# A change to a kernel

A Trainium2 kernel in Tile. Each change is traced through the code before it is run; then its result is given, and at the end why.

## The inputs

From the reference program:

~~~python
D_MODEL = 1024
BATCH = 1
SEQ = 512
DEPTH = 1
CHUNK = 64
D_MIX = D_MODEL
D_RNN = D_MIX // 2
RNN_BLOCKS = 8
RNN_BLOCK = D_RNN // RNN_BLOCKS
CONV_WIDTH = 4
RG_C = 8.0
N_HEADS = 8
HEAD_DIM = 64
D_ATTN = N_HEADS * HEAD_DIM
IDX_HEADS = 8
IDX_DIM = 64
TOPK_KEYS_MAX = 256
Q_BLOCK = 128
N_EXPERTS = 32
TOPK_EXPERTS = 4
D_FF = D_MODEL
SWIGLU_ALPHA = 1.702
SWIGLU_LIMIT = 7.0
MOE_BLOCK = 256
EPS = 1e-6
IN_SPLITS = [D_RNN, D_RNN, D_ATTN, D_ATTN, D_ATTN, IDX_HEADS * IDX_DIM, IDX_DIM, IDX_HEADS]
D_IN = sum(IN_SPLITS)
kernel_name = "hybrid_rglru_dsa_moe_adaln"
_drawn_inputs = setup_inputs
def setup_inputs(seed: int = 0) -> dict:
    key = jax.random.key(seed)
    ks = jax.random.split(key, 26)
    f32 = jnp.float32
    L = DEPTH
    def nrm(k, shape, scale):
        return jax.random.normal(k, shape, f32) * scale
    a_c = jax.random.uniform(ks[12], (L, D_RNN), f32, 0.81, 0.998)
    sig = a_c ** (1.0 / RG_C)
    return {
        "x": nrm(ks[0], (BATCH, SEQ, D_MODEL), 1.0),
        "c": nrm(ks[1], (BATCH, D_MODEL), 1.0),
        "w_ada": nrm(ks[2], (L, D_MODEL, 6 * D_MODEL), 0.5 * D_MODEL ** -0.5),
        "b_ada": nrm(ks[3], (L, 6 * D_MODEL), 0.02),
        "norm1_g": 1.0 + nrm(ks[4], (L, D_MODEL), 0.02),
        "w_in": nrm(ks[5], (L, D_MODEL, D_IN), D_MODEL ** -0.5),
        "conv_w": nrm(ks[6], (L, CONV_WIDTH, D_RNN), CONV_WIDTH ** -0.5),
        "conv_b": nrm(ks[7], (L, D_RNN), 0.02),
        "w_rg_a": nrm(ks[8], (L, RNN_BLOCKS, RNN_BLOCK, RNN_BLOCK), RNN_BLOCK ** -0.5),
        "b_rg_a": nrm(ks[9], (L, D_RNN), 0.02),
        "w_rg_x": nrm(ks[10], (L, RNN_BLOCKS, RNN_BLOCK, RNN_BLOCK), RNN_BLOCK ** -0.5),
        "b_rg_x": nrm(ks[11], (L, D_RNN), 0.02),
        "lru_lambda": jnp.log(sig) - jnp.log1p(-sig),
        "q_norm_g": 1.0 + nrm(ks[13], (L, HEAD_DIM), 0.02),
        "k_norm_g": 1.0 + nrm(ks[14], (L, HEAD_DIM), 0.02),
        "kidx_norm_g": 1.0 + nrm(ks[15], (L, IDX_DIM), 0.02),
        "rg_out_g": 1.0 + nrm(ks[16], (L, D_RNN), 0.02),
        "attn_out_g": 1.0 + nrm(ks[17], (L, D_ATTN), 0.02),
        "w_out": nrm(ks[18], (L, D_MIX, D_MODEL), D_MIX ** -0.5),
        "norm2_g": 1.0 + nrm(ks[19], (L, D_MODEL), 0.02),
        "w_router": nrm(ks[20], (L, D_MODEL, N_EXPERTS), D_MODEL ** -0.5),
        "b_router": nrm(ks[21], (L, N_EXPERTS), 0.01),
        "w1": nrm(ks[22], (L, N_EXPERTS, D_MODEL, 2 * D_FF), D_MODEL ** -0.5),
        "b1": nrm(ks[23], (L, N_EXPERTS, 2 * D_FF), 0.02),
        "w2": nrm(ks[24], (L, N_EXPERTS, D_FF, D_MODEL), D_FF ** -0.5),
        "b2": nrm(ks[25], (L, N_EXPERTS, D_MODEL), 0.02),
    }
def setup_inputs(seed=0):
    import zlib
    import numpy as np
    out = dict(_drawn_inputs(seed))
    spreads = {}
    factors = {'norm1_g': 3.487,
     'conv_b': 3.69,
     'b_rg_a': 8.0,
     'b_rg_x': 8.0,
     'q_norm_g': 8.0,
     'k_norm_g': 8.0,
     'kidx_norm_g': 4.812,
     'rg_out_g': 8.0,
     'attn_out_g': 8.0,
     'norm2_g': 3.954,
     'b_router': 7.618,
     'b1': 8.0,
     'b2': 43.744}
    for name, (base, spread) in spreads.items():
        noise = np.random.default_rng([zlib.crc32(name.encode()), seed]).standard_normal(out[name].shape)
        drawn = base * np.exp(spread * noise) if base else spread * noise
        out[name] = __import__('jax').numpy.asarray(drawn.astype(out[name].dtype))
    for name, factor in factors.items():
        out[name] = (out[name] * factor).astype(out[name].dtype)
    return out
~~~

## The kernel

This version passes the check below. Parts that the changes do not touch are left out, as marked.

~~~python
from contextlib import ExitStack
from functools import partial
import concourse.bass as bass
import concourse.tile as tile
from concourse import mybir
from concourse._compat import with_exitstack
F32 = mybir.dt.float32
F32R = mybir.dt.float32r
BF = mybir.dt.bfloat16
I32 = mybir.dt.int32
AF = mybir.ActivationFunctionType
OP = mybir.AluOpType
AX = mybir.AxisListType
PSUM = bass.MemoryType.PSUM
DRAM = bass.MemoryType.DRAM
S, D, H, HD, E, FF = 512, 1024, 8, 64, 32, 1024
NT = S // 128
KD = D // 128
EPS = 1e-6
NEG = -1.0e30
GONE = -3.0e38
LIMIT = 7.0
GLU_MAX = 6.9999532
CAP = 128
ARENA = 191
SLOT = 16
MAGIC = float(0x5F1FFFF9)
def at(ap, off, dims):
    return bass.AP(tensor=ap.tensor, offset=ap.offset + off, ap=dims)
@with_exitstack
def layer(ctx, tc, x, c, w_ada, b_ada, norm1_g, w_in, conv_w, conv_b, w_rg_a, b_rg_a, w_rg_x, b_rg_x,
# ... lines 32 to 34 left out
    V, A, T, G = nc.vector, nc.scalar, nc.tensor, nc.gpsimd
    dbg = dbg or {}
    def dump(name, t):
        if name in dbg:
            nc.gpsimd.dma_start(dbg[name], t)
    const = ctx.enter_context(tc.tile_pool(name="const", bufs=1))
    dram = ctx.enter_context(tc.tile_pool(name="dram", bufs=1, space=DRAM))
    psp = ctx.enter_context(tc.tile_pool(name="psp", bufs=1, space=PSUM))
    base = (nc.sbuf_usable_end - ARENA * 1024) // 1024 * 1024
    views = {}
    h2_d = dram.tile([S, D], F32, name="h2_d")
    mod_d = dram.tile([4, D], F32, name="mod_d")
    out_rows = out[0]
    bk = [psp.tile([128, 512], F32, name=f"bank{i}") for i in range(8)]
    turn = {}
    def bank(*which):
        n = turn[which] = turn.get(which, -1) + 1
        return bk[which[n % len(which)]]
    def mem(kb, *shape, dt=F32):
        n = 1
        for d in shape:
            n *= d
        key = (kb, n, dt)
        if key not in views:
            assert kb * 1024 % 32 == 0 and kb * 1024 + n * (2 if dt == BF else 4) <= nc.sbuf_usable_end - base
            views[key] = nc.alloc_sbuf_tensor_at(f"mem{len(views)}", [128, n], dt, offset=base + int(kb * 1024)).ap()
        v = views[key]
        if len(shape) > 1:
            names = "abcd"[:len(shape)]
            v = v.rearrange(f"p ({' '.join(names)}) -> p {' '.join(names)}", **dict(zip(names, shape)))
        return v
    def pair(kb, blocks, n, per, src):
        step = per * n / 256
        raw = [mem(kb + step * j, per, n) for j in range(blocks // per)]
        for j, t in enumerate(raw):
            src(t, slice(j * per, j * per + per))
        return raw, [mem(kb + step * j, per, n, dt=F32R) for j in range(blocks // per)]
    R = [SLOT * i for i in range(7)]
    hh, hl = mem(R[5], KD, S, dt=F32R), mem(R[6], KD, S, dt=F32R)
    qiT = mem(R[3], H, S, dt=F32R)
    zq, zk = mem(R[3], NT, 512), mem(R[3] + 8, NT, 512)
    yR, yB = mem(R[4], 4, S), mem(R[4] + 8, NT, 512)
    zv = mem(112, NT, 512)
# ... lines 78 to 85 left out
    rls = [mem(165.75 + 2 * j, S) for j in range(2)]
# ... lines 87 to 94 left out
    g1r = mem(157.75, D)
# ... lines 96 to 98 left out
    G.iota(jp, pattern=[[1, 128]], base=0, channel_multiplier=-1)
    ident = const.tile([128, 128], F32)
    V.tensor_scalar(ident, jp, 0.0, None, op0=OP.is_equal)
    later = const.tile([128, 128], BF)
    V.tensor_scalar(later, jp, 0.0, None, op0=OP.is_gt)
    onesb = const.tile([128, 128], BF)
    V.memset(onesb, 1.0)
    ones = const.tile([128, 32], F32)
    V.memset(ones, 1.0)
    slots = const.tile([128, 128], BF)
    G.iota(slots, pattern=[[1, 128]], base=0, channel_multiplier=0, allow_small_or_imprecise_dtypes=True)
    tok = const.tile([128, NT], F32)
    G.iota(tok, pattern=[[128, NT]], base=0, channel_multiplier=1, allow_small_or_imprecise_dtypes=True)
    fold = const.tile([128, E], F32)
# ... lines 113 to 115 left out
    def rstd_of(ss, n, name, t=None):
        if t is None:
            t = const.tile([128, 3, ss.shape[-1]], F32, name=name, tag=name, bufs=2)
        v, y, q = t[:, 0], t[:, 1], t[:, 2]
        V.tensor_scalar(v, ss, 1.0 / n, EPS, op0=OP.mult, op1=OP.add)
        yi = y.bitcast(I32)
        V.tensor_scalar(yi, v.bitcast(I32), 1, None, op0=OP.logical_shift_right)
        V.tensor_scalar(yi, yi, -1.0, MAGIC, op0=OP.mult, op1=OP.add)
        for a, b in ((0.703952253, 0.703952253 * 2.38924456), (0.5, 1.5), (0.5, 1.5)):
            V.scalar_tensor_tensor(q, y, -a, v, op0=OP.mult, op1=OP.mult)
            V.tensor_mul(q, q, y)
            V.scalar_tensor_tensor(y, q, b, y, op0=OP.add, op1=OP.mult)
        return y
    def hilo(hi, lo, src, sub=None):
        A.copy(hi, src)
        (sub or V).tensor_sub(lo, src, hi)
    def mm3(p, ah, al, bh, bl, k, n):
        T.matmul(p, ah, bh, start=(k == 0), stop=False)
        T.matmul(p, al, bh, start=False, stop=False)
        T.matmul(p, ah, bl, start=False, stop=(k == n - 1))
    for i in range(NT):
        nc.sync.dma_start(xn[:, i], x[0, i * 128:(i + 1) * 128, :])
    cc = const.tile([128, KD], F32)
    nc.scalar.dma_start(cc, at(c, 0, [[KD, 128], [1, KD]]))
# ... lines 140 to 142 left out
    for k in range(KD):
        nc.sync.dma_start(ada[k], wa_v[:, k, 0:2 * D])
    sv = mem(188, 128)[0:67]
    r0 = 0
# ... lines 147 to 155 left out
    def load_vki(t, ks):
        nc.sync.dma_start(t[:, :, 0:256], wi_v[:, ks, 2304:2560])
        nc.sync.dma_start(t[:, :, 256:328], wi_v[:, ks, 3072:3144])
    def load_in(kb, c0, n=512):
        return pair(kb, KD, n, 2, lambda t, ks: nc.sync.dma_start(t, wi_v[:, ks, c0:c0 + n]))
    def part_of(t, a, b):
        return [v[:, :, a:b] for v in t[0]], [v[:, :, a:b] for v in t[1]]
    ss = const.tile([128, NT], F32)
    for i in range(NT):
        A.activation(mem(R[0] + 4 * i, D), xn[:, i, :], AF.Square, accum_out=ss[:, i:i + 1])
    w_vki = pair(R[2], KD, 328, 2, load_vki)
    w_qi = load_in(R[0], 2560)
    w_xr = load_in(R[1], 0)
    rs1 = rstd_of(ss, D, "rs1")
    for i in range(NT):
        V.tensor_scalar(xn[:, i, :], xn[:, i, :], rs1[:, i:i + 1], None, op0=OP.mult)
    svt = const.tile([128, 67], F32)
# ... lines 173 to 176 left out
    cs = const.tile([128, KD], F32)
    A.activation(cs, cc, AF.Tanh, scale=0.5)
    V.scalar_tensor_tensor(cs, cs, 1.0, cc, op0=OP.add, op1=OP.mult)
    V.tensor_scalar(cs32, cs[:, :, None].to_broadcast([128, KD, 32]), 0.5, None, op0=OP.mult)
    xT = [mem(112 + 2 * k, S) for k in range(4)] + [mem(131.375 + 2 * k, S) for k in range(4)]
    pa = bank(6)
    for k in range(KD):
# ... lines 184 to 187 left out
        for i in range(NT):
            T.transpose(p[:, i * 128:(i + 1) * 128], xn[:, i, k * 128:(k + 1) * 128], ident)
        (A.copy if k % 2 else V.tensor_copy)(xT[k], p)
    ada1 = mem(184.75, 512)
    V.tensor_copy(ada1, pa)
# ... lines 193 to 195 left out
    A1 = const.tile([128, KD], F32)
    B1 = const.tile([128, KD], F32)
    for o, b, m in ((A1, 0, 64), (B1, 1, 0)):
        V.tensor_add(o.rearrange("p (g j) -> p g j", g=2), pt[:, :, m:m + 64:32].rearrange("p j g -> p g j"),
                     bcols[:, b, :].rearrange("p (g j) -> p g j", g=2))
    V.scalar_tensor_tensor(A1, A1, 1.0, bcols[:, 2, :], op0=OP.add, op1=OP.mult)
    for k in range(KD):
        h = mem(176.75 + 2 * (k % 4), S)
        (G if k % 2 else V).tensor_scalar(h, xT[k], A1[:, k:k + 1], B1[:, k:k + 1], op0=OP.mult, op1=OP.add)
        A.activation(hh[:, k, :], xT[k], AF.Identity, scale=A1[:, k:k + 1], bias=B1[:, k:k + 1])
        V.tensor_sub(hl[:, k, :], h, hh[:, k, :])
    V.tensor_scalar(svt[:, 20:28], svt[:, 20:28], 0.5, None, op0=OP.mult)
    cw = lambda j, b: svt[:, j * 4 + b:j * 4 + b + 1]
    cb = lambda b: svt[:, 16 + b:17 + b]
    bra = lambda b: svt[:, 20 + b:21 + b]
    brx = lambda b: svt[:, 24 + b:25 + b]
    grg = lambda b: svt[:, 32 + b:33 + b]
    gat = lambda b: svt[:, 36 + b:37 + b]
    gq, gk, gki = svt[:, 40:41], svt[:, 41:42], svt[:, 42:43]
    coef = const.tile([128, 4], F32)
    A.activation(coef, svt[:, 28:32], AF.Exp, scale=-1.0)
    A.activation(coef, coef, AF.Ln, bias=1.0)
    V.tensor_scalar(coef, coef, -4.0, None, op0=OP.mult)
    npiece = [0]
    def split_in(raw, low, sub=None):
        npiece[0] += 1
        hi = mem(whi_at[(npiece[0] + 1) % 2], KD, raw[0].shape[2], dt=F32R)
        for q in range(4):
            hilo(hi[:, 2 * q:2 * q + 2], low[q], raw[q], sub)
        return hi, lambda k: low[k // 2][:, k % 2]
    def tok_piece(t, evac, sub=None):
        n = t[0][0].shape[2]
        hi, lo = split_in(*t, sub)
        for i in range(NT):
            p = bank(0, 1)
            sl = slice(i * 128, (i + 1) * 128)
            for k in range(KD):
                mm3(p[:, :n], hh[:, k, sl], hl[:, k, sl], hi[:, k, :], lo(k), k, KD)
            evac(i, p)
    def ch_piece(t, evac, b0, sub=None):
        hi, lo = split_in(*t, sub)
        for b in range(2):
            p = bank(0, 1)
            sl = slice(b * 128, (b + 1) * 128)
            for k in range(KD):
                mm3(p, hi[:, k, sl], lo(k)[:, sl], hh[:, k, :], hl[:, k, :], k, KD)
            evac(b0 + b, p)
    def halves(piece, t, evac, sub=None):
        for a in range(2):
            piece(part_of(t, 256 * a, 256 * a + 256), *evac(a), sub)
    def ev_vki(i, p):
        A.copy(zv[:, i, 256:512], p[:, 0:256])
        A.copy(kiwi[:, i, :], p[:, 256:328])
    def ev_tok(z, c0):
        return lambda i, p: A.copy(z[:, i, c0:c0 + 256], p[:, :256])
    def ev_qi(b, p):
        a, o = 2 * b, 2 * b + 1
        A.copy(qiT[0:64, a, :], p[0:64])
        V.tensor_sub(qiT[64:128, a, :], p[0:64], qiT[0:64, a, :])
        A.copy(qiT[64:128, o, :], p[64:128])
        V.tensor_sub(qiT[0:64, o, :], p[64:128], qiT[64:128, o, :])
    def ev_xr(b, p):
        A.copy(xrp[:, b, 3:], p)
    def ev_xg(b, p):
        A.copy(gx[:, b, :], p)
    hi, lo = split_in(*w_vki, G)
    ps = [bk[j] for j in (0, 1, 4, 5)]
    for third in range(2):
        for k in range(KD):
            for i in range(NT):
                sl = slice(i * 128, (i + 1) * 128)
                if third:
                    T.matmul(ps[i][:, :328], hh[:, k, sl], lo(k), start=False, stop=(k == KD - 1))
                else:
                    T.matmul(ps[i][:, :328], hh[:, k, sl], hi[:, k, :], start=(k == 0), stop=False)
                    T.matmul(ps[i][:, :328], hl[:, k, sl], hi[:, k, :], start=False, stop=False)
    for i in range(NT):
        ev_vki(i, ps[i])
    halves(ch_piece, w_qi, lambda a: (ev_qi, 2 * a))
    ssk = const.tile([128, NT], F32)
    for i in range(NT):
        A.activation(rls[0][:, 0:HD], kiwi[:, i, 0:HD], AF.Square, accum_out=ssk[:, i:i + 1])
    rki = rstd_of(ssk, HD, "rs1")
    p = bank(4, 5)
    for i in range(NT):
        kd = kds.rearrange("p (i a d) -> p i a d", i=NT, a=2)[:, i]
        V.tensor_scalar(kd, kiwi[:, i, None, 0:HD].to_broadcast([128, 2, HD]), rki[:, i:i + 1], None, op0=OP.mult)
        T.transpose(p[:, i * 128:(i + 1) * 128], kd.rearrange("p a b -> p (a b)"), ident)
    A.activation(kih, p, AF.Copy, scale=gki)
    V.scalar_tensor_tensor(kil, p, gki, kih, op0=OP.mult, op1=OP.subtract)
    wis = const.tile([128, NT, H], F32)
    V.tensor_scalar(wis, kiwi[:, :, HD:], float(8 ** -0.5), None, op0=OP.mult)
    rl_n = [0]
    def scores(i):
        n = 128 * (i + 1)
        sc = mask[i]
        for h in range(H):
# ... lines 293 to 296 left out
            rl_n[0] += 1
            rl = rls[rl_n[0] % 2]
            A.activation(rl[:, :n], p[:, :n], AF.Relu, scale=float(HD ** -0.5))
            if h == 0:
                V.tensor_scalar(sc[:, :n], rl[:, :n], wis[:, i, 0:1], None, op0=OP.mult)
            else:
                V.scalar_tensor_tensor(sc[:, :n], rl[:, :n], wis[:, i, h:h + 1], sc[:, :n], op0=OP.mult, op1=OP.add)
        V.memset(sc[0:64, n - 64:n], NEG)
    m8s = [[const.tile([128, 8], F32, name=f"m8{i}{j}") for j in range(2)] for i in range(1, NT)]
    def select(i, r):
        sc, m8 = mask[i], m8s[i - 1][r % 2]
        V.max(m8, sc)
        V.match_replace(sc, m8, sc, GONE)
        if r == 15:
            V.tensor_scalar(sc, sc, 0.5 * GONE, NEG, op0=OP.is_gt, op1=OP.mult)
# ... lines 312 to 314 left out
    def load_bd():
        G.memset(bd, 0.0)
        for g, w in enumerate((w_rg_a, w_rg_x)):
            for s in range(2):
                nc.sync.dma_start(bd[s * 64:(s + 1) * 64, g, :, s * 64:(s + 1) * 64],
                                    w[0, s::2].rearrange("b i j -> i b j"))
    rg_u, rg_m = mem(174.75, 4, S), mem(182.75, 4, S)
    def rg_in(b):
        u, m, a = rg_u[:, b], rg_m[:, b], xrp[:, b, 3:]
        A.activation(u, xrp[:, b, 0:S], AF.Identity, scale=cw(0, b), bias=cb(b))
        for j in range(1, 4):
            V.scalar_tensor_tensor(u, xrp[:, b, j:j + S], cw(j, b), u, op0=OP.mult, op1=OP.add)
        pr, pi = bank(4, 5), bank(4, 5)
        T.matmul(pr, bd[:, 0, b, :], u, start=True, stop=True)
        T.matmul(pi, bd[:, 1, b, :], u, start=True, stop=True)
        A.activation(m, pr, AF.Tanh, scale=0.5, bias=bra(b))
        A.activation(pi, pi, AF.Tanh, scale=0.5, bias=brx(b))
        V.scalar_tensor_tensor(u, pi, 1.0, u, op0=OP.add, op1=OP.mult)
        A.activation(a, m, AF.Exp, scale=coef[:, b:b + 1], bias=coef[:, b:b + 1])
        A.activation(m, m, AF.Tanh, scale=coef[:, b:b + 1], bias=coef[:, b:b + 1])
        A.activation(pr, a, AF.Square)
        V.scalar_tensor_tensor(m, pr, 1.0, m, op0=OP.add, op1=OP.mult)
    def rg_out():
        A.activation(rg_m, rg_m, AF.Sqrt, scale=-0.25)
        A.activation(gx, gx, AF.Gelu_apprx_tanh)
        for b in range(4):
            G.tensor_mul(rg_u[:, b], rg_u[:, b], rg_m[:, b])
            V.tensor_tensor_scan(yR[:, b], xrp[:, b, 3:], rg_u[:, b], 0.0, OP.mult, OP.add)
            G.tensor_mul(yR[:, b], gx[:, b], yR[:, b])
    nld = [0]
    ats = (174.75, 182.75), (R[3], R[3] + 8, 157.75)
    def modulate(st):
        va, vb = ((2, 4), (3, 5))[st]
        brow, rowf, n2row = [mem(R[4] + 2 * j, 512) for j in range(3)]
        for u, v in enumerate((va, vb)):
            nc.sync.dma_start(brow[64 * u:64 * u + 64, :], at(b_ada, v * D, [[512, 2], [0, 32], [1, 512]]))
        if st == 0:
            nc.sync.dma_start(n2row[64:128, :], at(norm2_g, 0, [[512, 2], [0, 32], [1, 512]]))
        p = bank(7)
        for k in range(KD):
            nld[0] += 1
            t = mem(ats[st][nld[0] % len(ats[st])], 2, D)
            nc.sync.dma_start(t, wa_v[:, k].rearrange("p (v n) -> p v n", v=6)[:, va:vb + 1:vb - va])
            for g in range(4):
                T.matmul(p[32 * g:32 * g + 32, :], cs32[:, k, :], t[:, g // 2, 512 * (g % 2):512 * (g % 2) + 512],
                         start=(k == 0), stop=(k == KD - 1))
        V.tensor_add(rowf, p, brow)
        if st == 0:
            V.scalar_tensor_tensor(rowf[64:128, :], rowf[64:128, :], 1.0, n2row[64:128, :], op0=OP.add, op1=OP.mult)
        nc.sync.dma_start(mod_d[2 * st:2 * st + 2, :].rearrange("v (h n) -> (v h) n", h=2), rowf[0:128:32, :])
    for i in range(1, NT):
        scores(i)
    modulate(0)
    for r in range(16):
        select(1, r)
    G.memset(xrp[:, :, 0:3], 0.0)
    load_bd()
    w_xg = load_in(R[2], 512)
    halves(ch_piece, w_xr, lambda a: (ev_xr, 2 * a), G)
    w_k = load_in(R[0], 1536)
    modulate(1)
    for b in range(4):
        rg_in(b)
    halves(ch_piece, w_xg, lambda a: (ev_xg, 2 * a), G)
    rg_out()
    w_v = load_in(R[1], 2048, 256)
    dump("gx", gx)
    dump("xr", xrp)
    dump("yR", yR)
    def norm_heads(z, name, kb, tmp):
        sa = const.tile([128, NT * H], F32, name="sa" + name)
        for i in range(NT):
            sq = tmp[i % 2].rearrange("p (h d) -> p h d", h=H)
            A.activation(sq, z[:, i].rearrange("p (h d) -> p h d", h=H), AF.Square)
            V.reduce_sum(sa[:, i * H:(i + 1) * H], sq, axis=AX.X)
        return rstd_of(sa, HD, name, mem(kb, 3, NT * H)).rearrange("p (i h) -> p i h", i=NT)
    def prep_k(pr, r):
        k2 = mem(R[4] + 8 + 4 * (pr % 2), NT, 2, 2, HD)
        for i in range(NT):
            z = zk[:, i, pr * 128:(pr + 1) * 128].rearrange("p (h d) -> p h d", h=2)
            V.tensor_mul(k2[:, i], z[:, :, None, :].to_broadcast([128, 2, 2, HD]),
                         r[:, i, 2 * pr:2 * pr + 2, None, None].to_broadcast([128, 2, 2, HD]))
        for s in range(2):
            a = slice(64 * s, 64 * s + 64)
            p = bank(4, 5)
            for i in range(NT):
                T.transpose(p[:, i * 128:(i + 1) * 128], k2[:, i, s].rearrange("p a d -> p (a d)"), ident)
            A.activation(kh[:, 2 * pr + s, :], p, AF.Copy, scale=gk)
            V.scalar_tensor_tensor(kl[a, pr, :], p[a], gk[a], kh[a, 2 * pr + s, :], op0=OP.mult, op1=OP.subtract)
    def prep_q(pr):
        p = bank(4, 5)
        for i in range(NT):
            T.transpose(p[:, i * 128:(i + 1) * 128], zq[:, i, pr * 128:(pr + 1) * 128], ident)
        for s in range(2):
            a, b = slice(64 * s, 64 * s + 64), slice(64 - 64 * s, 128 - 64 * s)
            h = 2 * pr + s
            A.activation(qT[a, h, :], p[a], AF.Copy, scale=gq[a])
            V.scalar_tensor_tensor(qT[b, h, :], p[a], gq[a], qT[a, h, :], op0=OP.mult, op1=OP.subtract)
    def rows_of(t, v):
        nc.sync.dma_start(t, at(mod_d, v * D, [[0, 128], [1, D]]))
    def split_out(a, kb, g):
        raw, low = wo[a]
        hi = mem(kb, 4, D, dt=F32R)
        for b in range(4):
            G.tensor_mul(raw[b][:, 0], raw[b][:, 0], g1r)
            A.activation(hi[:, b], raw[b][:, 0], AF.Copy, scale=g(b))
            V.scalar_tensor_tensor(low[b][:, 0], raw[b][:, 0], g(b), hi[:, b], op0=OP.mult, op1=OP.subtract)
        return hi, [v[:, 0] for v in low]
    ssA = const.tile([128, NT], F32)
    mh, ml = mem(R[3] + 8, 4, S, dt=F32R), mem(R[4], 4, S, dt=F32R)
    def rg_half():
        p = bank(7)
        sq = mem(R[4] + 8, 4, S)
        for b in range(4):
            A.activation(sq[:, b], yR[:, b], AF.Square)
            T.matmul(p[32 * b:32 * b + 32, :], ones, sq[:, b], start=True, stop=True)
        V.tensor_copy(sq[:, 0], p)
        p = bank(7)
        for i in range(NT):
            T.matmul(p[:, i:i + 1], sq[:, 0, i * 128:(i + 1) * 128], fold[:, 0:1], start=True, stop=True)
        V.tensor_copy(ssA, p[:, 0:NT])
        r = rstd_of(ssA, 512, "rs1")
        for b in range(4):
            hilo(mh[:, b], ml[:, b], yR[:, b])
        wh, wl = split_out(0, R[1], grg)
        return r, wh, wl
    def rg_out_half(i, n, r, wh, wl):
        p = bank(0, 1, 2, 3)
        ns = slice(n * 512, (n + 1) * 512)
        for b in range(4):
            sl = slice(i * 128, (i + 1) * 128)
            mm3(p, mh[:, b, sl], ml[:, b, sl], wh[:, b, ns], wl[b][:, ns], b, 4)
        V.scalar_tensor_tensor(part[:, i, ns], p, r[:, i:i + 1], part[:, i, ns], op0=OP.mult, op1=OP.add)
    halves(tok_piece, w_k, lambda a: (ev_tok(zk, 256 * a),), G)
    rk = norm_heads(zk, "k", 191, rls)
    tok_piece(w_v, ev_tok(zv, 0))
    for pr in range(4):
        prep_k(pr, rk)
    w_q = load_in(R[2], 1024)
    wo_v = w_out[0].rearrange("(b p) n -> p b n", p=128)
    wo = [None, None]
    def load_wo(a):
        wo[a] = pair(R[2 * a], 4, D, 1, lambda t, bs: nc.sync.dma_start(t, wo_v[:, 4 * a + bs.start:4 * a + bs.stop]))
    load_wo(0)
    rows_of(g1r, 0)
    brt = const.tile([128, E], F32)
    nc.sync.dma_start(brt, at(b_router, 0, [[0, 128], [1, E]]))
    nc.sync.dma_start(wrt, w_router[0].rearrange("(p k) e -> p k e", k=KD))
    half_a = rg_half()
    halves(tok_piece, w_q, lambda a: (ev_tok(zq, 256 * a),))
    for i in range(NT):
        nc.sync.dma_start(part[:, i], x[0, i * 128:(i + 1) * 128, :])
    load_wo(1)
    rg = [partial(rg_out_half, i, n, *half_a) for i in (3, 2, 1, 0) for n in range(2)]
    for f in rg[0:4]:
        f()
    rq = norm_heads(zq, "q", 191.5, [mem(174.75 + 2 * j, S) for j in range(2)])
    for i in range(NT):
        z = zq[:, i].rearrange("p (h d) -> p h d", h=H)
        (G if i % 2 else V).tensor_mul(z, z, rq[:, i, :, None].to_broadcast([128, H, HD]))
    for pr in range(4):
        prep_q(pr)
    natt = [0]
    def attend(i, between):
        n = 128 * (i + 1)
        ts = slice(i * 128, (i + 1) * 128)
        po = bank(6, 7)
        sums = const.tile([128, 2, H], F32, name="sums", tag="sums", bufs=2)
        def values(h, PT):
            for j in range(i + 1):
                T.matmul(po[:, h * HD:(h + 1) * HD], PT[:, j, :], zv[:, j, h * HD:(h + 1) * HD],
                         start=(j == 0), stop=(j == i))
        for h in range(H):
            pr, s = h // 2, h % 2
            a = slice(64 * s, 64 * s + 64)
            p = bank(0, 1, 2, 3)
            T.matmul(p[:, :n], qT[:, h, ts], kh[:, h, :n], start=True, stop=False)
            T.matmul(p[:, :n], qT[a, h, ts], kl[a, pr, :n], start=False, stop=True)
            natt[0] += 1
            P, PT = Ps[natt[0] % 4], PTs[natt[0] % 4]
            low = const.tile([128, 1], F32, name="low", tag="low", bufs=4)
            V.tensor_tensor_reduce(P[:, :n], p[:, :n], mask[i], -float(HD ** -0.5), 3.0e38, OP.add, OP.min, low)
            A.activation(P[:, :n], P[:, :n], AF.Exp, scale=-1.0, bias=low, accum_out=sums[:, 0, h:h + 1])
            if s and between:
                between.pop(0)()
            pp = bank(4, 5)
            for j in range(i + 1):
                T.transpose(pp[:, j * 128:(j + 1) * 128], P[:, j * 128:(j + 1) * 128], ident)
            (A.copy if h % 2 else V.tensor_copy)(PT[:, 0:i + 1, :], pp[:, :n].rearrange("p (j q) -> p j q", j=i + 1))
            values(h, PT)
        V.reciprocal(sums[:, 1], sums[:, 0])
        V.tensor_mul(yB[:, i].rearrange("p (h d) -> p h d", h=H), po.rearrange("p (h d) -> p h d", h=H),
                     sums[:, 1, :, None].to_broadcast([128, H, HD]))
    selb = const.tile([128, NT, E], BF)
    gts = const.tile([128, NT, E], F32)
    c0 = const.tile([128, E], F32)
    def router_weights():
        cols = const.tile([128, 2, KD], F32, name="cols2")
        for j in range(2):
            nc.sync.dma_start(cols[:, j, :], at(mod_d, (1 + j) * D, [[KD, 128], [1, KD]]))
        p = bank(0, 1, 2, 3)
        for k in range(KD):
            T.matmul(p[:, :E], cols[:, 1, k:k + 1].to_broadcast([128, 128]), wrt[:, k, :], start=(k == 0), stop=(k == KD - 1))
        V.tensor_add(c0, p[:, :E], brt)
        V.tensor_mul(wrt, wrt, cols[:, 0, :, None].to_broadcast([128, KD, E]))
    def mix_in(i):
        y = yB[:, i]
        ssB = const.tile([128, 1], F32, name="ssB", tag="ssB", bufs=2)
        A.activation(sqB, y, AF.Square, accum_out=ssB)
        r = rstd_of(ssB, 512, "rB")
        bh, bl = [mem(R[3] + 2 * j, 4, 128, dt=F32R) for j in range(2)]
        p = bank(4, 5).rearrange("p (b t) -> p b t", b=4)
        for b in range(4):
            T.transpose(p[:, b], y[:, b * 128:(b + 1) * 128], ident)
        hilo(bh, bl, p)
        return bh, bl, r
    def mix_half(i, n, bh, bl, r, wh, wl):
        p = bank(0, 1, 2, 3)
        ns = slice(n * 512, (n + 1) * 512)
        for b in range(4):
            mm3(p, bh[:, b], bl[:, b], wh[:, b, ns], wl[b][:, ns], b, 4)
        V.scalar_tensor_tensor(part[:, i, ns], p, r, part[:, i, ns], op0=OP.mult, op1=OP.add)
    def router_tile(i):
        o = part[:, i]
        x2T, h2 = mem((116, 112, R[0], R[0])[i], KD, 128), mem((128, 124, R[0] + 4, R[0] + 4)[i], D)
        for q in range(2):
            p = bank(4, 5)
            for k in range(4):
                T.transpose(p[:, k * 128:(k + 1) * 128], o[:, 4 * q + k::KD], ident)
            A.copy(x2T[:, 4 * q:4 * q + 4, :], p.rearrange("p (k t) -> p k t", k=4))
        ss2 = const.tile([128, 1], F32, name="ss2", tag="ss2", bufs=2)
        A.activation(h2, o, AF.Square, accum_out=ss2)
        p = bank(0, 1, 2, 3)
        for k in range(KD):
            T.matmul(p[:, :E], x2T[:, k, :], wrt[:, k, :], start=(k == 0), stop=(k == KD - 1))
        r = rstd_of(ss2, D, "r2")
        lg = const.tile([128, E], F32, name="lgr", tag="lgr", bufs=2)
        V.scalar_tensor_tensor(lg, p[:, :E], r, c0, op0=OP.mult, op1=OP.add)
        if "logits" in dbg:
            nc.gpsimd.dma_start(dbg["logits"][i * 128:(i + 1) * 128, :], lg)
        m8 = const.tile([128, 12], F32, name="m8r", tag="m8r", bufs=2)
        V.max(m8[:, 0:8], lg)
        V.tensor_scalar(m8[:, 8:12], m8[:, 0:4], -1.0, None, op0=OP.mult)
        V.memset(m8[:, 4:8], 3.0e38)
        mr = const.tile([128, E], F32, name="mr", tag="mr", bufs=2)
        V.match_replace(mr, m8[:, 0:8], lg, GONE)
        V.tensor_scalar(selb[:, i, :], mr, 0.5 * GONE, None, op0=OP.is_lt)
        st = const.tile([128, 6], F32, name="str", tag="str", bufs=2)
        A.activation(st[:, 2:6], m8[:, 0:4], AF.Exp, bias=m8[:, 8:9], accum_out=st[:, 0:1])
        A.activation(lg, lg, AF.Exp, bias=m8[:, 8:9])
        for q in range(2):
            ns = slice(q * 512, (q + 1) * 512)
            V.scalar_tensor_tensor(h2[:, ns], o[:, ns], r, A2r[:, ns], op0=OP.mult, op1=OP.mult)
            (V if q else G).tensor_add(h2[:, ns], h2[:, ns], sh2r[:, ns])
        nc.gpsimd.dma_start(h2_d[i * 128:(i + 1) * 128, :], h2)
        V.reciprocal(st[:, 1:2], st[:, 0:1])
        V.scalar_tensor_tensor(gts[:, i, :], lg, st[:, 1:2], selb[:, i, :], op0=OP.mult, op1=OP.mult)
    for r in range(16):
        for i in (2, 3):
            select(i, r)
    upto_me = mem(191.5, 128, dt=BF)
    V.tensor_sub(upto_me, onesb, later)
    attend(3, rg[4:6])
    half_b = split_out(1, R[5], gat)
    b1t = const.tile([96, 2 * FF], BF)
    for n in range(2):
        ns = slice(n * FF, (n + 1) * FF)
        b1f = mem(R[3] + 4, FF)
        for j in range(3):
            nc.sync.dma_start(b1f[32 * j:32 * j + 32], b1[0, :, ns])
        b1o = b1f[0:96].rearrange("p (f two) -> p f two", two=2)[:, :, 1]
        G.tensor_scalar(b1o, b1o, 1.0, None, op0=OP.add)
        G.tensor_copy(b1t[:, ns], b1f[0:96])
        for j in range(1, 3):
            for q in range(j, 3):
                c = slice(32 * q, 32 * q + 32)
                G.tensor_sub(b1f[c], b1f[c], b1t[c, ns])
                G.tensor_copy(b1t[c, ns], b1f[c])
    m3 = mix_in(3)
    attend(2, rg[6:7] + [partial(mix_half, 3, n, *m3, *half_b) for n in range(2)])
    m2 = mix_in(2)
    attend(1, rg[7:8] + [partial(mix_half, 2, n, *m2, *half_b) for n in range(2)])
    router_weights()
    for t, v in ((A2r, 1), (sh2r, 2)):
        rows_of(t, v)
    router_tile(3)
    m1 = mix_in(1)
    attend(0, [partial(mix_half, 1, n, *m1, *half_b) for n in range(2)])
    router_tile(2)
    m0 = mix_in(0)
    for n in range(2):
        mix_half(0, n, *m0, *half_b)
    router_tile(1)
    router_tile(0)
    BT = 32
    BLOCKS = [3, 3] + [4] * 6 + [3] * 10 + [2] * 12 + [1] * 2
    ranks = {n: [r for r in range(2, E) if BLOCKS[r] == n] for n in (1, 2, 3, 4)}
    ORDER = [0, 1] + [ranks[n].pop(0) for n in [4, 2, 3, 2, 3] * 5 + [4, 2, 1, 2, 1]]
    NBS = [BLOCKS[r] for r in ORDER]
    xgs = [mem(144, D), mem(112, D), mem(116, D)]
    xTs = [mem(124 + 4 * j, KD, CAP) for j in range(2)]
    aT = mem(132, 4, 2, 128)
    biasb = [mem(136 + 2 * j, 512) for j in range(2)]
    act = mem(140, 4, 256)
    ys = mem(120, D)
    g2h = mem(187, 512)
    b2f = mem(183, D)
    ysum = mem(189, 512)
# ... lines 623 to 625 left out
    idx_all = const.tile([128, E], I32)
    gate_h = const.tile([128, 2, E], F32)
    spread = mem(180, 256).rearrange("p (r m b t) -> p r m b t", r=2, m=2, b=2)
    foldb = const.tile([128, 2], BF)
    rpos = const.tile([128, E], F32)
    tgs = [const.tile([128, 2, 8], F32, name=f"rtg{j}") for j in range(2)]
    sels = const.tile([128, NT, E], BF)
    gtss = const.tile([128, NT, E], F32)
    perm = const.tile([128, E], F32)
    permb = const.tile([128, E], BF)
    ids = const.tile([128, E], I32)
    cnt = const.tile([128, E], F32)
    pos = const.tile([128, NT, E], F32)
    pay = const.tile([128, NT, E, 5], BF)
    gone = const.tile([128, E], F32)
# ... lines 641 to 645 left out
    for i in range(NT):
        G.memset(pay[:, i, :, 0], float(i))
        G.tensor_copy(pay[:, i, :, 1], tok[:, 0:1].to_broadcast([128, E]))
    for j in range(E):
        G.memset(rpos[:, j:j + 1], float(ORDER[j]))
        G.memset(gone[:, j:j + 1], float(BT * NBS[j]))
    for j in range(2):
        nc.sync.dma_start(g2h[64 * j:64 * j + 64, :], at(mod_d, 3 * D + 512 * j, [[0, 64], [1, 512]]))
    for i in range(NT):
        nc.sync.dma_start(b2f[32 * i:32 * i + 32], b2[0])
    def places(sel, gate, c0, c1):
        n = c1 - c0
        pp, pn = bank(2, 3), bank(2, 3)
        for i in range(NT):
            c = slice(i * E, i * E + n)
            for j in range(i):
                T.matmul(pp[:, c], onesb, sel[:, j, c0:c1], start=(j == 0), stop=False)
# ... lines 663 to 666 left out
        un, df, rem = [mem(132 + 0.5 * j, NT, E)[:, :, 0:n] for j in range(3)]
        V.tensor_add(un, pn[:, :NT * E].rearrange("p (i e) -> p i e", i=NT)[:, :, 0:n], tok[:, :, None].to_broadcast([128, NT, n]))
        V.tensor_sub(df, pp[:, :NT * E].rearrange("p (i e) -> p i e", i=NT)[:, :, 0:n], un)
        V.tensor_mul(df, df, sel[:, :, c0:c1])
# ... lines 671 to 677 left out
    def rank_experts():
        p = bank(2, 3)
        for i in range(NT):
            T.matmul(p[32 * i:32 * i + 32, 0:128], gts[:, i, :], ident, start=True, stop=True)
        A.copy(gT, p[:, 0:128])
        pc = bank(2, 3)
        for j in range(NT):
            T.matmul(pc[:, 0:E], onesb, selb[:, j, :], start=(j == 0), stop=(j == NT - 1))
        key = mem(133.5, 3, E)
        mine = mem(134, 8)
        V.tensor_scalar(key[:, 1], slots[:, 0:E], -1.0, float(E - 1), op0=OP.mult, op1=OP.add)
        V.tensor_scalar(key[:, 2, 0:2], key[:, 1, 0:2], float(E * 1024), None, op0=OP.mult)
        V.tensor_add(key[:, 1, 0:2], key[:, 1, 0:2], key[:, 2, 0:2])
        V.scalar_tensor_tensor(key[:, 0], pc[:, 0:E], float(E), key[:, 1], op0=OP.mult, op1=OP.add)
        V.tensor_mul(key[:, 2], key[:, 0], fold)
        V.reduce_sum(mine[:, 1:2], key[:, 2], axis=AX.X)
# ... lines 694 to 701 left out
        p = bank(2, 3)
        T.matmul(p[:, 0:E], tok[0:E, 0:1].to_broadcast([E, 128]), perm[0:E], start=True, stop=True)
        V.tensor_copy(ids, p[:, 0:E])
        V.tensor_scalar(sels, gtss, 0.0, None, op0=OP.is_gt)
# ... lines 706 to 709 left out
    def wslot(blocks, n, src):
        nslot[0] += 1
        kb = slots_at[(nslot[0] - 1) % len(slots_at)]
        t = [mem(kb + 8 * j, blocks, n) for j in range(2)]
        for j in range(2):
            nc.sync.dma_start(t[j], src(j))
        return t
    nroute = [0]
    def route(e0, n, place=None, load=None):
        place = place or (lambda i, e: pos[:, i, e:e + 1])
        load = load or (lambda i, e: pay[:, i, e, :])
        p = bank(4, 5)
        for e in range(e0, e0 + n):
            oh = mem(181 + e % 2, NT, CAP, dt=BF)
            for i in range(NT):
                V.tensor_scalar(oh[:, i, :], slots, place(i, e), None, op0=OP.is_equal)
# ... lines 726 to 728 left out
        v = const.tile([128, 8, 5], F32, name="rtv", tag="rtv", bufs=2)
        nroute[0] += 1
        tg = tgs[nroute[0] % 2]
        V.tensor_copy(v[:, :n], p[:, :8 * n].rearrange("p (n c) -> p n c", c=8)[:, :, 0:5])
        V.scalar_tensor_tensor(tg[:, 0, :n], v[:, :n, 0], 128.0, v[:, :n, 1], op0=OP.mult, op1=OP.add)
        V.tensor_copy(idx_all[:, e0:e0 + n], tg[:, 0, :n])
        V.tensor_add(v[:, :n, 2], v[:, :n, 2], v[:, :n, 3])
# ... lines 736 to 740 left out
    def gather(r, to, nb):
        a = slice(0, BT * nb)
        G.indirect_dma_start(out=xgs[to][a], out_offset=None, in_=h2_d,
                             in_offset=bass.IndirectOffsetOnAxis(ap=idx_all[a, r:r + 1], axis=0))
    def turn_x(j, frm, nb):
        n = BT * (4 if nb == 3 else nb)
        for q in range(2):
            p = bank(4, 5).rearrange("p (k t) -> p k t", k=4)
            for k in range(4):
                T.transpose(p[:, k, 0:n], xgs[frm][0:n, 4 * q + k::KD], ident[0:n, 0:n])
            (V.tensor_copy if q else A.copy)(xTs[j % 2][:, 4 * q:4 * q + 4, 0:n], p[:, :, 0:n])
    def bias(j, col):
        p = bank(4, 5)
        for n in range(4):
            T.matmul(p[32 * n:32 * n + 32, :], col[0:96].to_broadcast([96, 32]), b1t[:, n * 512:(n + 1) * 512], start=True, stop=True)
        A.copy(biasb[j % 2], p)
    def load_up(src):
        return [t for q in range(4) for t in wslot(1, 2 * FF, lambda j: src[:, 2 * q + j:2 * q + j + 1, :])]
    def load_down(src):
        return [t for q in range(2) for t in wslot(2, D, lambda j: src[:, 2 * q + j])]
    def up(j, w, nb):
        xT = xTs[j % 2]
        for k in range(KD):
            for b in range(nb):
                for n in range(4):
                    T.matmul(bk[b][32 * n:32 * n + 32, :], xT[:, k, BT * b:BT * b + BT], w[k][:, 0, n * 512:(n + 1) * 512],
                             start=(k == 0), stop=(k == KD - 1))
    def glu(j, nb):
        for b in range(nb):
            V.tensor_add(bk[b], bk[b], biasb[j % 2])
            u = bk[b].rearrange("p (f two) -> p f two", two=2)
            A.activation(act[:, b], u[:, :, 0], AF.Gelu_apprx_sigmoid)
            V.tensor_scalar(u[:, :, 1], u[:, :, 1], LIMIT + 1.0, 1.0 - LIMIT, op0=OP.min, op1=OP.max)
            V.scalar_tensor_tensor(act[:, b], act[:, b], GLU_MAX, u[:, :, 1], op0=OP.min, op1=OP.mult)
    def turn_act(nb):
        for r in range((nb + 1) // 2):
            p = bank(4, 5).rearrange("p (b c t) -> p b c t", b=2, c=2)
            m = min(2, nb - 2 * r)
            for b in range(m):
                for c in range(2):
                    T.transpose(p[:, b, c], act[:, 2 * r + b, c::2], ident)
            (V.tensor_copy if r else A.copy)(aT[:, 2 * r:2 * r + m], p[:, 0:m])
    def down(w, nb):
        for n in range(4):
# ... lines 785 to 796 left out
    def add_out(j, nb):
        for h in range((nb + 1) // 2):
            for m in range(2):
                p, ns = bk[6 + h], slice(m * 512, (m + 1) * 512)
                a = slice(64 * m, 64 * m + 64)
                if nb - 2 * h == 1:
                    a, c1 = slice(64 * m, 64 * m + 32), slice(64 * m + 32, 64 * m + 64)
                    A.copy(ysum[a], p[c1])
                    V.tensor_add(ysum[a], p[a], ysum[a])
                    p = ysum
                V.scalar_tensor_tensor(ys[64 * h:64 * h + a.stop - a.start, ns], p[a], gate_h[a, h, j:j + 1], g2h[a],
                                       op0=OP.mult, op1=OP.mult)
        a = slice(0, BT * nb)
        G.indirect_dma_start(out=out_rows, out_offset=bass.IndirectOffsetOnAxis(ap=idx_all[a, j:j + 1], axis=0),
                             in_=ys[a], in_offset=None, compute_op=OP.add)
    def gated_bias():
        g2r = mem(120, D)
        nc.sync.dma_start(g2r, at(mod_d, 3 * D, [[0, 128], [1, D]]))
        V.tensor_mul(b2f, b2f, g2r)
        for n in range(2):
            ns = slice(n * 512, (n + 1) * 512)
            for i in range(NT):
                p = bank(0, 1, 2, 3, 6, 7)
                T.matmul(p, gT[32 * i:32 * i + 32], b2f[32 * i:32 * i + 32, ns], start=True, stop=True)
                V.tensor_add(part[:, i, ns], part[:, i, ns], p)
        for i in range(NT):
            nc.scalar.dma_start(out_rows[i * 128:(i + 1) * 128, :], part[:, i])
    w1_of = lambda e: w1[0, e].rearrange("e (p k) n -> p (e k) n", k=KD)
    w2_of = lambda e: w2[0, e].rearrange("e (n p c) d -> p (e n) c d", n=4, c=2)
    whose = {}
    def expert(j):
        if j < 2:
            return slice(j, j + 1)
        if j not in whose:
            whose[j] = nc.values_load(ids[0:1, j:j + 1], engines=[mybir.EngineType.SP], min_val=0, max_val=E - 1)
        return bass.ds(whose[j], 1)
# ... lines 833 to 862 left out
    nb = const.tile([128, E], F32)
    upto = const.tile([128, E], F32)
# ... lines 865 to 869 left out
    V.tensor_scalar(nb, over, 0.0, None, op0=OP.is_gt)
# ... lines 871 to 874 left out
    more = const.tile([128, 1], I32)
    V.tensor_copy(more, upto[:, E - 1:E])
    now = const.tile([128, 1], F32)
    V.memset(now, 0.0)
    selb1 = const.tile([128, 1], BF)
    blocks = nc.values_load(more[0:1, 0:1], min_val=0, max_val=E * S // CAP)
    with tc.For_i(0, blocks, 1):
        col = const.tile([128, 6], F32)
        ei = const.tile([128, 1], I32)
        hot = mem(112.5, E)
        V.tensor_scalar(wk, upto, now, None, op0=OP.is_le)
# ... lines 886 to 894 left out
        V.tensor_scalar(now, now, 1.0, None, op0=OP.add)
# ... lines 896 to 926 left out
_INS = ['x', 'c', 'w_ada', 'b_ada', 'norm1_g', 'w_in', 'conv_w', 'conv_b', 'w_rg_a', 'b_rg_a', 'w_rg_x', 'b_rg_x',
        'lru_lambda', 'q_norm_g', 'k_norm_g', 'kidx_norm_g', 'rg_out_g', 'attn_out_g', 'w_out', 'norm2_g',
        'w_router', 'b_router', 'w1', 'b1', 'w2', 'b2']
def kernel(**inputs):
# ... lines 931 to 935 left out
    for name in _INS:
        a = np.ascontiguousarray(inputs[name])
        arrays[f"in_{name}_dram"] = a
        args.append(nc.dram_tensor(f"in_{name}_dram", a.shape, mybir.dt.from_np(a.dtype), kind="ExternalInput").ap())
    args.append(nc.dram_tensor("out_0_dram", (1, S, D), F32, kind="ExternalOutput").ap())
# ... lines 941 to 945 left out
~~~

## The check

Each version is built for the chip and then run in the instruction-level simulator with its race detector on. The run must end, and the outputs must be finite and agree with the reference within bounds. A version can fail by a data race, a semaphore race, a deadlock, NaN or inf, wrong values, a read of memory that it has not written, or a refusal by the build. The simulator fills memory that was never written with NaN and refuses most reads of bytes that still belong to an earlier tile. Tile gives a tile its slot at its first write; tiles of one tag take their slots in the order in which the code first writes them, while other ready work may be reordered; a deadlock over slots is found when the kernel is built. The race detector takes semaphore waits and drains, with what follows from them, as order. Queue order serves between TensorE's matmuls and transposes, except in the row-tile case below; on another engine it does not order a compute instruction's write after an earlier compute instruction's read, whatever the distance. It also counts as data races, when nothing orders them, two engines on one PSUM bank and 32-partition quadrant, reads included; two matmuls from different row tiles of one tiling mode into one bank and quadrant; and two Pool instructions in which different Q7 cores both read or both write the same 16 partitions, the cores being counted from each operand's start partition. A wait on an engine's compute instruction covers its earlier compute instructions. Most reads of SBUF or PSUM bytes last written under another tensor's name are refused, padding included.

## Change 1, to the kernel above

~~~diff
--- before.py
+++ after.py
@@ -371,13 +371,14 @@
     load_bd()
     w_xg = load_in(R[2], 512)
     halves(ch_piece, w_xr, lambda a: (ev_xr, 2 * a), G)
-    w_k = load_in(R[0], 1536)
+    w_q = load_in(R[0], 1024)
     modulate(1)
     for b in range(4):
         rg_in(b)
+    w_k = load_in(R[1], 1536)
     halves(ch_piece, w_xg, lambda a: (ev_xg, 2 * a), G)
     rg_out()
-    w_v = load_in(R[1], 2048, 256)
+    w_v = load_in(R[2], 2048, 256)
     dump("gx", gx)
     dump("xr", xrp)
     dump("yR", yR)
@@ -416,12 +417,12 @@
         raw, low = wo[a]
         hi = mem(kb, 4, D, dt=F32R)
         for b in range(4):
-            G.tensor_mul(raw[b][:, 0], raw[b][:, 0], g1r)
+            V.tensor_mul(raw[b][:, 0], raw[b][:, 0], g1r)
             A.activation(hi[:, b], raw[b][:, 0], AF.Copy, scale=g(b))
             V.scalar_tensor_tensor(low[b][:, 0], raw[b][:, 0], g(b), hi[:, b], op0=OP.mult, op1=OP.subtract)
         return hi, [v[:, 0] for v in low]
     ssA = const.tile([128, NT], F32)
-    mh, ml = mem(R[3] + 8, 4, S, dt=F32R), mem(R[4], 4, S, dt=F32R)
+    mh, ml = mem(R[3], 4, S, dt=F32R), mem(R[4], 4, S, dt=F32R)
     def rg_half():
         p = bank(7)
         sq = mem(R[4] + 8, 4, S)
@@ -445,35 +446,53 @@
             sl = slice(i * 128, (i + 1) * 128)
             mm3(p, mh[:, b, sl], ml[:, b, sl], wh[:, b, ns], wl[b][:, ns], b, 4)
         V.scalar_tensor_tensor(part[:, i, ns], p, r[:, i:i + 1], part[:, i, ns], op0=OP.mult, op1=OP.add)
-    halves(tok_piece, w_k, lambda a: (ev_tok(zk, 256 * a),), G)
-    rk = norm_heads(zk, "k", 191, rls)
-    tok_piece(w_v, ev_tok(zv, 0))
-    for pr in range(4):
-        prep_k(pr, rk)
-    w_q = load_in(R[2], 1024)
+    b1t = const.tile([96, 2 * FF], BF)
+    def split_b1():
+        for n in range(2):
+            ns = slice(n * FF, (n + 1) * FF)
+            b1f = mem(161.75, FF)
+            for j in range(3):
+                nc.sync.dma_start(b1f[32 * j:32 * j + 32], b1[0, :, ns])
+            b1o = b1f[0:96].rearrange("p (f two) -> p f two", two=2)[:, :, 1]
+            V.tensor_scalar(b1o, b1o, 1.0, None, op0=OP.add)
+            A.copy(b1t[:, ns], b1f[0:96])
+            V.tensor_sub(b1f[0:96], b1f[0:96], b1t[:, ns])
+            for q in (1, 2):
+                c = slice(32 * q, 32 * q + 32)
+                A.copy(b1t[c, ns], b1f[c])
+            V.tensor_sub(b1f[64:96], b1f[64:96], b1t[64:96, ns])
+            A.copy(b1t[64:96, ns], b1f[64:96])
     wo_v = w_out[0].rearrange("(b p) n -> p b n", p=128)
     wo = [None, None]
     def load_wo(a):
         wo[a] = pair(R[2 * a], 4, D, 1, lambda t, bs: nc.sync.dma_start(t, wo_v[:, 4 * a + bs.start:4 * a + bs.stop]))
-    load_wo(0)
+    halves(tok_piece, w_q, lambda a: (ev_tok(zq, 256 * a),), G)
     rows_of(g1r, 0)
     brt = const.tile([128, E], F32)
     nc.sync.dma_start(brt, at(b_router, 0, [[0, 128], [1, E]]))
     nc.sync.dma_start(wrt, w_router[0].rearrange("(p k) e -> p k e", k=KD))
+    load_wo(0)
+    rq = norm_heads(zq, "q", 191.5, rls)
+    for i in range(NT):
+        z = zq[:, i].rearrange("p (h d) -> p h d", h=H)
+        V.tensor_mul(z, z, rq[:, i, :, None].to_broadcast([128, H, HD]))
+    k_half = lambda a: tok_piece(part_of(w_k, 256 * a, 256 * a + 256), ev_tok(zk, 256 * a), G)
+    k_half(0)
+    for pr in range(4):
+        prep_q(pr)
     half_a = rg_half()
-    halves(tok_piece, w_q, lambda a: (ev_tok(zq, 256 * a),))
+    k_half(1)
+    split_b1()
+    rk = norm_heads(zk, "k", 191, rls)
+    tok_piece(w_v, ev_tok(zv, 0), G)
     for i in range(NT):
         nc.sync.dma_start(part[:, i], x[0, i * 128:(i + 1) * 128, :])
     load_wo(1)
+    for pr in range(4):
+        prep_k(pr, rk)
     rg = [partial(rg_out_half, i, n, *half_a) for i in (3, 2, 1, 0) for n in range(2)]
     for f in rg[0:4]:
         f()
-    rq = norm_heads(zq, "q", 191.5, [mem(174.75 + 2 * j, S) for j in range(2)])
-    for i in range(NT):
-        z = zq[:, i].rearrange("p (h d) -> p h d", h=H)
-        (G if i % 2 else V).tensor_mul(z, z, rq[:, i, :, None].to_broadcast([128, H, HD]))
-    for pr in range(4):
-        prep_q(pr)
     natt = [0]
     def attend(i, between):
         n = 128 * (i + 1)
@@ -522,7 +541,7 @@
         ssB = const.tile([128, 1], F32, name="ssB", tag="ssB", bufs=2)
         A.activation(sqB, y, AF.Square, accum_out=ssB)
         r = rstd_of(ssB, 512, "rB")
-        bh, bl = [mem(R[3] + 2 * j, 4, 128, dt=F32R) for j in range(2)]
+        bh, bl = [mem(R[3] + 8 + 2 * j, 4, 128, dt=F32R) for j in range(2)]
         p = bank(4, 5).rearrange("p (b t) -> p b t", b=4)
         for b in range(4):
             T.transpose(p[:, b], y[:, b * 128:(b + 1) * 128], ident)
@@ -576,20 +595,6 @@
     V.tensor_sub(upto_me, onesb, later)
     attend(3, rg[4:6])
     half_b = split_out(1, R[5], gat)
-    b1t = const.tile([96, 2 * FF], BF)
-    for n in range(2):
-        ns = slice(n * FF, (n + 1) * FF)
-        b1f = mem(R[3] + 4, FF)
-        for j in range(3):
-            nc.sync.dma_start(b1f[32 * j:32 * j + 32], b1[0, :, ns])
-        b1o = b1f[0:96].rearrange("p (f two) -> p f two", two=2)[:, :, 1]
-        G.tensor_scalar(b1o, b1o, 1.0, None, op0=OP.add)
-        G.tensor_copy(b1t[:, ns], b1f[0:96])
-        for j in range(1, 3):
-            for q in range(j, 3):
-                c = slice(32 * q, 32 * q + 32)
-                G.tensor_sub(b1f[c], b1f[c], b1t[c, ns])
-                G.tensor_copy(b1t[c, ns], b1f[c])
     m3 = mix_in(3)
     attend(2, rg[6:7] + [partial(mix_half, 3, n, *m3, *half_b) for n in range(2)])
     m2 = mix_in(2)
~~~

### Trace

1. The hunks, in order.
 - a: `w_q = load_in(R[0], 1024)` replaces the early `w_k` load. `w_k` goes to R[1] after `rg_in`, and `w_v` goes to R[2].
 - b: in `split_out`, the multiply by `g1r` moves from G to V. `mh` moves from R[3]+8 to R[3].
 - c: `b1t` and a new `split_b1` with `b1f` at 161.75. Work is reordered to q projection, `load_wo(0)`, q norm with `rls`, `k_half(0)`, `prep_q`, `rg_half`, `k_half(1)`, `split_b1`, k norm, `w_v`, `part` load, `load_wo(1)`, `prep_k`, `rg`.
 - d: `bh`, `bl` in `mix_in` move to R[3]+8 and R[3]+10.
 - e: the old b1 block after `attend(3)` is removed.

2. Addresses in KiB: R[0]=0, R[1]=16, R[2]=32, R[3]=48, R[4]=64, R[5]=80, R[6]=96. `mem` keys a tensor by (kb, n, dt), so one range can carry several names, and an F32 view and an F32R view of it are different tensors.

3. Hunk a, `w_q`. For n=512 and per=2, `step = per * n / 256` is 4, so the raw tensors are at 0, 4, 8, 12. The earlier owner of R[0] is `w_qi`, last read by `halves(ch_piece, w_qi, ...)`, before this load in code order. The old `w_k` load sat at the same point in the same range. Closed.

4. Hunk a, `w_k` and `w_v`. `w_k` occupies 16, 20, 24, 28 up to 32. `w_xr` held that range and is finished by `halves(ch_piece, w_xr, ...)`, which precedes the load. `w_v` has n=256, step 2, and covers 32 to 40. `w_xg` was there and is consumed by `halves(ch_piece, w_xg, ...)` two lines earlier. The loads displace nothing live; how long `w_k` must survive is taken up in step 7.

5. Hunk b. Is the V multiply legal? `raw[b][:, 0]` and `g1r` are both [128, 1024] F32 in SBUF starting at partition 0, and the output overwrites the first input element for element. Two SBUF inputs in one quadrant avoid the cross-quadrant hang that the Trainium skill describes for VectorE. Legal.

 `mh` at 48 to 56 covers `zq`. `prep_q` reads `zq` for pr 0 to 3 before `rg_half` writes `mh`, and `rg_half` follows in the code. `zk` at 56 to 64 stays alive until `prep_k`, which the old `mh` address would have hit; the new one does not. Closed.

6. Hunk c, first operations. `halves(tok_piece, w_q, ..., G)` passes `sub` as the third argument of `tok_piece`; the subtraction is on SBUF operands only, so GpSimd may do it. `load_wo(0)` writes 0 to 16 after both halves of `w_q` are consumed. `norm_heads(zq, "q", 191.5, rls)` uses the two 2 KiB `rls` tensors, last used by k-index scoring and free here.

 `prep_q` now writes `qT` before `k_half(1)` and `w_v`, which still write `hi` at `whi_at`. The declarations of `qT`, `kh`, `kl` and `whi_at` are left out, so their overlap cannot be judged from the printed lines.

7. Hunk c, `k_half` around `rg_half`. The sequence is `k_half(0)`, then `half_a = rg_half()`, then `k_half(1)`. `k_half = lambda a: tok_piece(part_of(w_k, 256 * a, 256 * a + 256), ...)` slices one half of each `w_k` tensor and calls `split_in` at call time.
 - Trip a=0: `hilo(hi[...], low[q], raw[q], sub)` for q = 0 to 3 reads `raw[q][:, :, 0:256]`, the tensors at 16, 20, 24, 28, as the DMA wrote them. It writes `low[q]`, the F32R alias, over columns 0:256 only. Columns 256:512 remain only as raw F32.
 - Does `rg_half` leave 16 to 32 alone? Its last statements are `wh, wl = split_out(0, R[1], grg)` and the return. In `split_out`, `hi = mem(kb, 4, D, dt=F32R)` with kb=16 and n=4096 is 16 KiB: exactly 16 to 32.
 - The loop fills it: for b=0, `A.activation(hi[:, b], raw[b][:, 0], AF.Copy, scale=g(b))` writes 16 to 20, all 1024 columns; b=1 writes 20 to 24; b=2 writes 24 to 28; b=3 writes 28 to 32. The whole `w_k` range is overwritten on all 128 partitions.
 - Trip a=1: `A.copy(hi, src)` reads `raw[0][:, :, 256:512]` of the tensor (16, 1024, F32), then those at 20, 24, 28. Those bytes were last written under the name (16, 4096, F32R). No DMA reloads `w_k` in between.

8. Could the second half have been saved elsewhere first? `split_in` in `k_half(0)` fills its `hi` only with the slice it is given, columns 0:256. `part_of` makes views, not copies. The rest of `w_k` exists nowhere but 16 to 32, so the read at a=1 needs the destroyed bytes.

9. Could scheduling put the a=1 read before the `split_out` write? In code order the write precedes the read on the same bytes. If overlap is tracked by address, as the in-place raw/low aliasing requires, the read follows the write. The first copy in `split_in` is also a ScalarE instruction issued after the four ScalarE activations, and the Trainium skill gives ScalarE a strict FIFO queue. The read therefore meets bytes owned by another tensor and is refused.

 A further effect: the a=1 subtraction would write `low` over parts of `wh`, which `rg_out_half` reads later. That is a second foreign-name read, behind the first.

10. Hunk c, `split_b1`. `b1f` covers 161.75 to 165.75, between `g1r` (157.75 to 161.75) and `rls` (165.75). The modulation tile at 157.75 is past its last matmul. Three DMAs fill partitions 0 to 95, and every later read stays within 96. First term on all 96 rows; residual; second term on rows 32 to 95; residual on 64 to 95; third term there. This gives the same three-term split as the removed block. Start partitions 0, 32 and 64 match between operands. `b1t` is declared before use at its old size. Closed.

11. Hunks d and e. `bh`, `bl` cover 56 to 60, over `zk`, dead after `prep_k` and before `mix_in(3)`; `mh` at 48 to 56 is still needed by `rg[7]` in `attend(1)` and is not touched. The removed block's `b1t` is produced earlier by `split_b1`, long before `bias` reads it. `k2` at 72 to 80 now follows `rg_half`'s `sq`; `prep_k` writes it before reading it, and `yB` is written by `attend` before `mix_in` reads it. Closed.

12. Weighing. The fault of step 7 lies on every schedule that keeps code order: `rg_half` turns R[1] into the scaled output weights while half of `w_k` is still unread. The first symptom is a refused read of another tensor's data in `k_half(1)`, ahead of any comparison of values. The unseen placement of `qT` is a lesser, undecided matter. A race report would need the overlap to go unordered, which step 9 speaks against. The forecast is a refused read.

Verdict before the run: it reads memory that it has not written, or goes out of bounds (chance of passing: 3 in 100).

### Result

The version read memory that it had not written, or went out of bounds.

~~~text
RuntimeError: Attempt to read data for sbuf tensor mem55_189 (id: 70) accessed memory that's potentially conflicting with
  - mem105_1624 (line 60, id: 140)
~~~

## Trying a fix

Step 7 found this fault. mem55_189 is likely a raw `w_k` tensor and mem105_1624 the `wh` tensor from `split_out(0, R[1], grg)`; line 60 is only the allocation in `mem`. A repair must finish `k_half(1)` before `rg_half()`, keeping every address.

~~~diff
--- before.py
+++ after.py
@@ -481,6 +481,6 @@
     for pr in range(4):
         prep_q(pr)
+    k_half(1)
     half_a = rg_half()
-    k_half(1)
     split_b1()
     rk = norm_heads(zk, "k", 191, rls)
~~~

Both halves of `w_k` are now consumed before `wh` takes 16 to 32, and no later low part lands on `wh`. `mh` still follows `prep_q`, and `sq` still precedes `k2` on 72 to 80. No space is added. The unseen places of `qT` against `whi_at`, and of whatever lies near `b1f`, could show a second fault; a pass is still likelier. Chance of passing: 82 in 100.

The patched version passed the check.

The run confirms that the read in `k_half(1)` was the fault and that nothing behind it fails this check; the patched version was not run on a chip. The patch cures it at the same addresses. It gives up having `rg_half` ahead of `k_half(1)`. The try's sentence that a repair must finish `k_half(1)` before `rg_half()` is too strict: for this fault only the `split_out` call in `rg_half` needs to come later, so moving that call alone is another place to mend. The reading of both names in the message stays only likely, because it rests on left-out lines.

## Why change 1 failed

The rule is the check's: most reads of bytes last written under another tensor's name are refused, this one among them. In the kernel before the change the same `split_out` was safe: `w_k` stood at R[0], and `w_v` at R[1] was consumed by `tok_piece(w_v, ev_tok(zv, 0))` before `rg_half()`. A chip would be harmed (not run): in the failing order the second half of the key projection would use scaled output weights, as the code's addresses show.

The trace in hindsight. The forecast was right. Step 7 decided it, and step 8 closed the escape that the half was saved elsewhere. The result agrees with step 9's reading that the order is kept: a refused read came, no race report. The second fault in step 9, `low` written over `wh`, is absent from the patched version, where `split_out` runs after `k_half(1)`. Step 6 left `qT` against `whi_at` open because their declarations are left out; the patched version keeps `prep_q` before `k_half(1)` and passes, which settles it for this check.

To carry over. When a change splits the use of a loaded buffer into two calls and puts another routine between them, list every address range that routine writes, its helpers included, against the part not yet read.
